# A change to a kernel

A Trainium2 kernel in raw Bass. Each change is traced through the code before it is run; then its result is given, and at the end why.

## The inputs

From the reference program:

~~~python
D_MODEL = 1024
BATCH = 1
SEQ = 512
DEPTH = 1
CHUNK = 64
Q_BLOCK = 128
MIX_WIDTH = D_MODEL
CONV_CH = MIX_WIDTH // 2
CONV_K = 31
N_HEADS = 8
V_HEAD_DIM = (MIX_WIDTH - CONV_CH) // N_HEADS
QK_NOPE_DIM = 64
QK_ROPE_DIM = 32
QK_HEAD_DIM = QK_NOPE_DIM + QK_ROPE_DIM
Q_LORA_RANK = D_MODEL // 4
KV_LORA_RANK = D_MODEL // 8
ROPE_THETA = 10000.0
IN_WIDTH = 2 * CONV_CH + Q_LORA_RANK + KV_LORA_RANK + QK_ROPE_DIM
N_GROUPS = 4
EXPERTS_PER_GROUP = 8
N_EXPERTS = N_GROUPS * EXPERTS_PER_GROUP
TOP_K = 2
D_EXPERT = D_MODEL // 4
EPS = 1e-6
DEPTH_2 = 2
HEAD_DIM = 64
SWA_Q_HEADS = 8
SWA_KV_HEADS = 2
SWA_G = SWA_Q_HEADS // SWA_KV_HEADS
DSA_Q_HEADS = 8
DSA_KV_HEADS = 1
DSA_G = DSA_Q_HEADS // DSA_KV_HEADS
IDX_HEADS = 8
IDX_DIM = 32
TOPK_MAX = 256
WINDOW = 128
BLOCK = 128
PLE_DIM = 256
MIX_WIDTH_2 = (SWA_Q_HEADS + DSA_Q_HEADS) * HEAD_DIM
D_FF = -(-(8 * D_MODEL) // (3 * 256)) * 256
DN_ALPHA = (2 * DEPTH_2) ** 0.25
DN_BETA = (8 * DEPTH_2) ** -0.25
NEG = -1e30
def setup_inputs(seed=0):
    out = dict(first_inputs(seed))
    for name, value in second_inputs(seed + 1).items():
        if name != "x":
            out[name + "_2"] = value
    return out
def setup_inputs(seed=0):
    import zlib
    import numpy as np
    out = dict(_drawn_inputs(seed))
    spreads = {}
    factors = {'b_ada': 4.89,
     'norm_mix': 8.0,
     'conv_b': 8.0,
     'conv_ln_g': 8.0,
     'conv_ln_b': 8.0,
     'q_a_norm': 8.0,
     'kv_a_norm': 8.0,
     'q_norm': 8.0,
     'k_norm': 8.0,
     'norm_ffn': 7.461,
     'b_group': 64.0,
     'b_expert': 8.0,
     'attn_sinks_2': 8.0,
     'idx_k_g_2': 64.0,
     'idx_k_b_2': 64.0}
    for name, (base, spread) in spreads.items():
        noise = np.random.default_rng([zlib.crc32(name.encode()), seed]).standard_normal(out[name].shape)
        drawn = base * np.exp(spread * noise) if base else spread * noise
        out[name] = __import__('jax').numpy.asarray(drawn.astype(out[name].dtype))
    for name, factor in factors.items():
        out[name] = (out[name] * factor).astype(out[name].dtype)
    return out
~~~

## The kernel

This version passes the check below. Parts that the changes do not touch are left out, as marked.

~~~python
from contextlib import ExitStack
import numpy as np
import concourse.bass as bass
from concourse import mybir
P = 128
F32, F32R, BF16, I32 = mybir.dt.float32, mybir.dt.float32r, mybir.dt.bfloat16, mybir.dt.int32
ALU = mybir.AluOpType
ACT = mybir.ActivationFunctionType
AX = mybir.AxisListType.X
S, D = 512, 1024
T, C8 = S // P, D // P
CONV, TAPS = 512, 31
MC = CONV // P
PAD = TAPS - 1
NH, NOPE, ROPE, VD = 8, 64, 32, 64
QK = NOPE + ROPE
QR, KR = D // 4, D // 8
LAT = QR + KR + ROPE
# ... lines 19 to 37 left out
ARENA = 53200
CREDIT = 4
THETA = 10000.0
TWO_PI = [6.28125, 0.0019350051879882812, 3.0199159819567e-07]
DN_SLOTS = 6
ROUND = 12582912.0
QA, KA, VA, QB, KB, VB, QI, KI, WI = 0, 512, 640, 768, 1280, 1344, 1408, 1664, 1696
IN_CUTS = [(QI, IN2), (QA, KA), (KA, QB), (QB, KB), (KB, QI)]
TURNED = [("qi", 0), ("qi", 1), ("ki", 0), ("qa", 0), ("qa", 1), ("qa", 2), ("qa", 3), ("ka", 0), ("ka", 1),
          ("kb", 0), ("qb", 0), ("qb", 1), ("qb", 2), ("qb", 3)]
WINDOWED = [*range(1, T), 0]
UNITS = [(kind, t, h) for kind, t in [("a", t) for t in WINDOWED[:-1]] + [("b", t) for t in WINDOWED] + [("a", 0)] for h in range(8)]
# ... lines 50 to 55 stand in the diff
    def __init__(self, before=None):
        self.before = before or [0] * 8
        self.uses = [0] * 8
        self.where = {}
        self.next = 0
    def take(self, key, bank=None, among=8):
        if bank is None:
            bank = self.next % among
            self.next = bank + 1
        self.where[key] = (bank, self.uses[bank])
        self.uses[bank] += 1
class Chain:
    def __init__(self, eng, sem):
        self.eng, self.sem, self.n = eng, sem, 0
    def mark(self, ins):
        ins.then_inc(self.sem, 1)
        self.n += 1
    def settle(self):
        self.eng.wait_ge(self.sem, self.n)
    def link(self, ins):
        self.mark(ins)
        self.settle()
# ... lines 78 to 80 left out
def plan_first():
    b = Banks()
    for j in range(4):
        b.take(("ada", j))
# ... lines 85 to 87 left out
        b.take(("hT", c))
    for m in range(MC):
        b.take(("val", m))
        b.take(("gate", m))
    for t in range(T):
        b.take(("lat", t))
    for n in range(3):
        b.take(("latT", n))
    for t in range(T):
        for half in range(2):
            b.take(("q", t, half))
# ... lines 99 to 105 stand in the diff
    b.next = 0
    for t in range(T):
        b.take(("o", t), bank=6 + t % 2)
        for h in range(NH):
            b.take(("s", t, h), among=6)
            b.take(("pT", t, h), among=6)
    b.next = 0
    for j in range(4):
        b.take(("oT", j))
    b.take(("mean",))
    b.take(("var",))
# ... lines 117 to 187 left out
    pe.matmul(ps, xh, wh, start=start, stop=False)
    pe.matmul(ps, xh, wl, start=False, stop=False)
    return pe.matmul(ps, xl, wh, start=False, stop=stop)
def build(nc, i, out, stop=None):
    ctx = ExitStack()
    with ctx:
# ... lines 194 to 202 left out
        def at(off, *shape, dt=F32):
            n = int(np.prod(shape))
            ap = arena[:, off:off + n]
            if dt == BF16:
                ap = arena[:, off:off + n // 2].bitcast(BF16)
            elif dt == I32:
                ap = ap.bitcast(I32)
            if len(shape) == 2:
                return ap.rearrange("p (a b) -> p a b", a=shape[0])
            if len(shape) == 3:
                return ap.rearrange("p (a b c) -> p a b c", a=shape[0], b=shape[1])
            if len(shape) == 4:
                return ap.rearrange("p (a b c d) -> p a b c d", a=shape[0], b=shape[1], c=shape[2])
            return ap
# ... lines 217 to 223 left out
        def sem(name):
            return ctx.enter_context(nc.semaphore(name))
# ... lines 226 to 228 left out
        ident = new(P)
        ones = new(P)
# ... lines 231 to 242 left out
        spare = new(2)
        first_small = cursor[0]
        c_in = new(C8)
        c_silu = new(C8)
        b_ada = new(6, C8)
        g_mix = new(C8)
        g_ffn = new(C8)
        mod = new(4, C8)
        conv_w = new(MC, TAPS)
        conv_b = new(MC)
        cln_g = new(MC)
        cln_b = new(MC)
        qa_g = new(2)
        kva_g = new(1)
# ... lines 257 to 262 left out
        r_q = new(2, T)
# ... lines 264 to 287 left out
        gate_f = new(D)
        cursor[0] += -cursor[0] % 8
        X = new(T, D)
        H = new(T, D)
        HT = new(C8, S)
        base = cursor[0]
        rt0 = base
        ada_w = [at(base, C8, 512), at(base + 4096, C8, 512)]
        w_out = at(base, C8, D)
        off = base + 8192
        w_in = at(off, C8, IN1)
# ... lines 299 to 304 stand in the diff
        w_kv = at(off, NH * (NOPE + VD))
        off += NH * (NOPE + VD)
        w_route = at(off, C8, NG + NE)
        off += C8 * (NG + NE)
        U = at(off, MC, PAD + S)
        off += MC * (PAD + S)
        DW = at(off, MC, S)
        mod_row0 = at(off, 2048)
        off += MC * S
        LATB = at(off, T, LAT)
        tap_rows = at(off, CONV)
# ... lines 316 to 327 stand in the diff
        sqs = at(off, NH, QK)
        stat = at(off, 2, 512)
        xtmp = at(off + 1024, 2, 512)
        off += 2048
        assert off <= ARENA, off
        H0 = cursor[0] - C8 * S - T * D
        Q = at(H0, T, NH, QK)
        rope_t = QT.rearrange("p h n -> p (h n)")[:, 0:4 * T * NH * 16].rearrange("p (k n) -> p k n", k=4)
        O = at(H0, T, NH * VD)
        mixT = HT
        ring = [at(base + n * SLOT, C8, 2, FE) for n in range(4)]
# ... lines 339 to 341 left out
        off = base + 4 * SLOT
# ... lines 343 to 443 left out
        class Use:
            def __init__(self, banks):
                self.b = banks
            def begin(self, pe, key, i=0):
                n, u = self.b.where[key]
                if self.b.before[n] + u > 0:
                    pe.wait_ge(bank_free[n], self.b.before[n] + u + i * self.b.uses[n])
                return bank[n]
            def full(self, ins, key):
                ins.then_inc(bank_full[self.b.where[key][0]], 1)
            def read(self, eng, key, i=0):
                n, u = self.b.where[key]
                eng.wait_ge(bank_full[n], self.b.before[n] + u + 1 + i * self.b.uses[n])
                return bank[n]
            def free(self, ins, key):
                ins.then_inc(bank_free[self.b.where[key][0]], 1)
            def evacuated(self, eng, key, i=0):
                n, u = self.b.where[key]
                eng.wait_ge(bank_free[n], self.b.before[n] + u + 1 + i * self.b.uses[n])
            def all_evacuated(self, eng, keys, i=0):
                last = {self.b.where[key][0]: key for key in sorted(keys, key=lambda k: self.b.where[k][1])}
                for key in last.values():
                    self.evacuated(eng, key, i)
        u1 = Use(b1)
# ... lines 468 to 473 left out
                self.n += 1
            def wait(self, eng, layer, k):
                eng.wait_ge(self.sem, layer * self.per + k)
        s_x = sem("x_loaded")
        s_small = sem("small_loaded")
        s_c = sem("c_loaded")
        s_ada = [sem("ada_loaded0"), sem("ada_loaded1")]
        s_win = sem("w_in_loaded")
        s_wq = sem("w_q_loaded")
        s_wout = sem("w_out_loaded")
        s_const = sem("constants")
# ... lines 485 to 490 stand in the diff
        s_modrow = sem("mod_row_done")
        s_mod = sem("mod_done")
        s_sig = sem("gate_sigmoid")
        s_conv = sem("conv_taps_done")
        s_cent = sem("conv_centred")
        s_csq = sem("conv_squared")
        s_cstd = sem("conv_std")
        s_cnorm = sem("conv_normalised")
        s_yconv = sem("conv_out")
        s_angle = sem("angles")
        s_trig = sem("trig_done")
        s_latss = sem("latent_sums")
        s_latr = sem("latent_rstd")
        s_latn = sem("latents_normalised")
# ... lines 505 to 606 left out
        def _(sp):
            sp.dma_start(c_in, i["c"].rearrange("b (p c) -> (b p) c", c=C8)).then_inc(s_c, 16)
            def load_ada(j):
                if j >= 2:
                    u1.evacuated(sp, ("ada", j - 2))
                sp.dma_start(ada_w[j % 2], i["w_ada"][0, :, j * 512:(j + 1) * 512]
# ... lines 613 to 623 left out
            for n in (10, 11):
                u1.evacuated(sp, ("ada", n))
# ... lines 626 to 642 left out
            for c in range(C8):
                u1.evacuated(sp, ("xsT", 0, c))
# ... lines 645 to 712 left out
        small = [
# ... lines 714 to 718 left out
            (g_ffn, i["norm_ffn"][0].rearrange("(p c) -> p c", c=C8)),
            (qa_g, i["q_a_norm"][0].rearrange("(c p) -> p c", p=P)),
            (kva_g, i["kv_a_norm"][0].rearrange("(c p) -> p c", p=P)),
# ... lines 722 to 730 left out
        ]
        small += [(tap_rows[0:TAPS], i["conv_w"][0])]
        SMALL = 16 * len(small)
        @block.gpsimd
        def _(pool):
            own = Chain(pool, link_pool)
            for k, (dst, src) in enumerate(small):
                pool.dma_start(dst, src, allow_slow_non_contiguous=True).then_inc(s_small, 16)
            own.mark(pool.memset(ident, 0.0))
            own.mark(pool.memset(ones, 1.0))
            own.mark(pool.memset(before_me, 1.0))
            own.mark(pool.memset(chunk_mask, 0.0))
            own.mark(pool.memset(own_mask, 0.0))
            own.mark(pool.memset(prev_mask, 0.0))
            own.mark(pool.memset(half_neg, -0.5))
            own.mark(pool.memset(eps_col, EPS))
            own.mark(pool.memset(U[:, :, 0:PAD], 0.0))
            own.settle()
            own.mark(pool.affine_select(ident, ident, [[-1, P]], ALU.not_equal, 1.0, base=0, channel_multiplier=1))
            own.mark(pool.affine_select(before_me, before_me, [[1, P]], ALU.is_gt, 0.0, base=0, channel_multiplier=-1))
            own.mark(pool.memset(chunk_mask[0:CHUNK, CHUNK:P], NEG))
            own.mark(pool.affine_select(own_mask, own_mask, [[-1, P]], ALU.is_ge, NEG, base=0, channel_multiplier=1))
            own.mark(pool.affine_select(prev_mask, prev_mask, [[1, P]], ALU.is_gt, NEG, base=0, channel_multiplier=-1))
            own.settle()
            pool.tensor_copy(ident_b, ident).then_inc(s_const, 1)
            pool.wait_ge(s_ss, T)
            own.link(pool.tensor_scalar(rstd, ss, 1.0 / D, EPS, ALU.mult, ALU.add))
            pool.tensor_tensor(rstd, rstd, half_neg, ALU.pow).then_inc(s_rstd, 1)
            pool.wait_ge(s_latss, 2 * T)
            own.mark(pool.tensor_scalar(r_q[:, 0], ss_q[:, 0], 1.0 / QR, EPS, ALU.mult, ALU.add))
            own.mark(pool.tensor_scalar(r_q[:, 1], ss_q[:, 1], 1.0 / KR, EPS, ALU.mult, ALU.add))
            own.settle()
            pool.tensor_tensor(r_q[:, 0], r_q[:, 0], half_neg, ALU.pow).then_inc(s_latr, 1)
            pool.tensor_tensor(r_q[:, 1], r_q[:, 1], half_neg, ALU.pow).then_inc(s_latr, 1)
            pool.wait_ge(s_x1, T)
# ... lines 766 to 769 left out
            own.settle()
# ... lines 771 to 785 left out
            u1.evacuated(pool, ("slots",))
# ... lines 787 to 800 left out
            own.settle()
# ... lines 802 to 819 left out
        def _(act):
            own = Chain(act, link_act)
            act.wait_ge(s_c, 16)
            act.activation(c_silu, c_in, ACT.Silu).then_inc(s_silu, 1)
# ... lines 824 to 830 left out
            for j in range(4):
                ps = u1.read(act, ("ada", j))
                u1.free(act.copy(mod_row0[:, j * 512:(j + 1) * 512], ps[:]), ("ada", j))
# ... lines 834 to 838 left out
            for m in range(MC):
                ps = u1.read(act, ("gate", m))
                if m >= 2:
                    u1.evacuated(act, ("val", m - 2))
                u1.free(act.activation(sig[:, m % 2], ps[:], ACT.Sigmoid), ("gate", m))
            for t in range(T):
                ps = u1.read(act, ("lat", t))
                u1.free(act.copy(LATB[:, t], ps[:, 0:LAT]), ("lat", t))
                u1.evacuated(act, ("lat", t))
                if t:
                    act.wait_ge(s_latss, 2 * t)
                act.activation(junk[:, 0:QR], LATB[:, t, 0:QR], ACT.Square, accum_out=ss_q[:, 0, t:t + 1]).then_inc(s_latss, 1)
                act.wait_ge(s_latss, 2 * t + 1)
                act.activation(junk[:, 0:KR], LATB[:, t, QR:QR + KR], ACT.Square, accum_out=ss_q[:, 1, t:t + 1]).then_inc(s_latss, 1)
            for t in range(T):
                for half in range(2):
                    hs = slice(4 * half, 4 * half + 4)
                    ps = u1.read(act, ("q", t, half))
                    u1.free(act.copy(Q[:, t, hs], ps[:, 0:384].rearrange("p (h d) -> p h d", d=QK)), ("q", t, half))
                    ps = u1.read(act, ("kv", t, half))
                    kv = ps[:].rearrange("p (h d) -> p h d", d=NOPE + VD)
# ... lines 860 to 870 stand in the diff
            n = 0
            for t in range(T):
                for h in range(NH):
                    w = (t + 1) * P
                    act.wait_ge(s_negmax, n + 1)
                    if n >= 3:
                        u1.evacuated(act, ("pT",) + divmod(n - 3, NH))
                    ps = u1.read(act, ("s", t, h))
                    ins = act.activation(Pr[:, n % 3, 0:w], ps[:, 0:w], ACT.Exp, bias=nmx[:, t, h:h + 1],
                                         scale=QK ** -0.5, accum_out=lsum[:, t, h:h + 1])
                    u1.free(ins, ("s", t, h))
                    n += 1
            for j in range(4):
                ps = u1.read(act, ("oT", j))
                u1.free(act.copy(mixT[:, 4 + j], ps[:]), ("oT", j))
            for m in range(MC):
# ... lines 887 to 892 left out
            for m in range(MC):
# ... lines 894 to 918 left out
            def copy_at(n, s):
                act.wait_ge(m_at, n + 1 + CREDIT)
                act.wait_ge(m_y, n - 2 + 1 + CREDIT)
                act.copy(AT[:, s % 2], bank[2 + s % 2][:, 0:2 * P].rearrange("p (c m) -> p c m", c=2)).then_inc(m_atc, 1)
            def copy_y(n, it, s):
                act.wait_ge(m_y, n + 1 + CREDIT)
                act.wait_ge(m_st[s], SCATTERED + 16 * it)
                act.copy(Y[:, s, 512:], bank[5 + 2 * (s % 2)][:]).then_inc(m_yb, 1)
# ... lines 927 to 942 left out
            with act.Fori(0, LAYERS) as l:
                own.restart()
                def take_in(t, j):
                    a, b = IN_CUTS[j]
                    ps = u2.read(act, ("in", t, j), l)
                    u2.free(act.copy(PJ[:, t, a:b], ps[:, 0:b - a]), ("in", t, j))
                def take_turned(key, dst):
                    ps = u2.read(act, key, l)
                    u2.free(act.copy(dst, ps[:]), key)
                def take_tile(kind, t):
                    for half in range(2):
                        ps = u2.read(act, (kind, t, half), l)
                        u2.free(act.copy(HT[:, 4 * half:4 * half + 4, t * P:(t + 1) * P], ps[:].rearrange("p (c m) -> p c m", c=4)),
                                (kind, t, half))
                def split_x1(t):
                    for half in range(2):
                        ps = u2.read(act, ("x1T", t, half), l)
                        y_xhi.inc(act.copy(HT_hi[:, 4 * half:4 * half + 4, t * P:(t + 1) * P], ps[:].rearrange("p (c m) -> p c m", c=4)))
                def gate_up_high(it, s):
# ... lines 962 to 964 left out
                    act.copy(gu_hi[s], gu[s]).then_inc(f_hi, 1)
# ... lines 966 to 970 left out
                def down_high(f):
# ... lines 972 to 974 left out
                    act.copy(dn_hi[f % 2], w_dn[:, f % DN_SLOTS])
                    act.wait_ge(f_a, l * FC + f + 1 + CREDIT)
                    y_dhi.inc(act.copy(a_hi[f % 2], aT[:, f]))
# ... lines 978 to 994 left out
                own.mark(act.activation(spare, eps_col, ACT.Exp))
# ... lines 996 to 1001 left out
                def take_pt(n):
# ... lines 1003 to 1007 left out
                    u2.free(act.copy(PT2[:, n % 3, 0:w], ps[:, 0:w]), ("pT", kind, t, h))
                for n, (kind, t, h) in enumerate(UNITS):
# ... lines 1010 to 1012 left out
                    if n >= 4:
                        u2.evacuated(act, ("pT",) + UNITS[n - 4], l)
# ... lines 1015 to 1034 left out
                for c in range(C8):
                    y_ghi.inc(act.copy(pg_hi[:, c], w_pg[:, c]))
# ... lines 1037 to 1057 left out
                    ff_silu(it, 0)
                    gate_up_high(it + 1, 0)
                    ff_silu(it, 1)
                gate_up_high(FC // 2 - 1, 1)
                ff_silu(FC // 2 - 1, 0)
                for f in range(2):
                    down_high(f)
                ff_silu(FC // 2 - 1, 1)
                for f in range(2, FC):
                    down_high(f)
                own.settle()
        @block.vector
# ... lines 1070 to 1076 stand in the diff
                for t in range(T):
                    own.mark(dve.tensor_scalar(sin[:, t], freqs[:, f0:f0 + n], pos[:, blk, t:t + 1], None, ALU.mult))
                own.settle()
                own.link(dve.tensor_scalar(cos, sin, 1 / (2 * np.pi), ROUND, ALU.mult, ALU.add))
                own.link(dve.tensor_scalar(cos, cos, -ROUND, None, ALU.add))
                for part in TWO_PI:
                    own.link(dve.scalar_tensor_tensor(sin, cos, -part, sin, ALU.mult, ALU.add))
                own.link(dve.tensor_scalar(sin, sin, 3.1415925, -3.1415925, ALU.min, ALU.max))
                own.link(dve.tensor_scalar(cos, sin, -1.0, None, ALU.mult))
                own.link(dve.tensor_tensor(cos, cos, sin, ALU.min))
                own.mark(dve.tensor_scalar(cos, cos, float(np.pi / 2), None, ALU.add))
            angles(trig[:, 0, 0], trig[:, 0, 1], 0, 0, 16)
            angles(trig[:, 1, 0], trig[:, 1, 1], 1, 0, 16)
            angles(trig64[:, 0], trig64[:, 1], 1, 16, 32)
            own.settle()
            dve.tensor_copy(ss_q[:, 0, 0:1], pos[:, 0, 0:1]).then_inc(s_angle, 1)
            ps = u1.read(dve, ("taps",))
            u1.free(dve.tensor_copy(conv_w, ps[:, 0:MC * 32].rearrange("p (m k) -> p m k", m=MC)[:, :, 0:TAPS]), ("taps",))
            dve.wait_ge(s_rstd, 1)
            for t in range(T):
                dve.tensor_scalar(H[:, t], X[:, t], rstd[:, t:t + 1], None, ALU.mult).then_inc(s_xhat, 1)
            def modulation(n, gain):
                ps = u1.read(dve, ("modT", n))
                pm = ps[:, 0:2 * C8].rearrange("p (v c) -> p v c", v=2)
                own.link(dve.tensor_tensor(mod[:, 2 * n:2 * n + 2], pm, b_ada[:, 3 * n:3 * n + 2], ALU.add))
                u1.free(dve.tensor_scalar(mod[:, 2 * n + 1], mod[:, 2 * n + 1], 1.0, None, ALU.add), ("modT", n))
                u1.evacuated(dve, ("modT", n))
                dve.tensor_tensor(mod[:, 2 * n + 1], mod[:, 2 * n + 1], gain, ALU.mult).then_inc(s_mod, 1)
            modulation(0, g_mix)
            dve.wait_ge(s_mod, 1)
            for c in range(1, C8, 2):
# ... lines 1108 to 1126 stand in the diff
                    own.mark(dve.tensor_scalar(DW[:, m], U[:, m, 0:S], conv_w[:, m, 0:1], conv_b[:, m:m + 1], ALU.mult, ALU.add))
                    return
                own.settle()
                ins = dve.scalar_tensor_tensor(DW[:, m], U[:, m, k:k + S], conv_w[:, m, k:k + 1], DW[:, m], ALU.mult, ALU.add)
                if k < TAPS - 1:
# ... lines 1132 to 1139 stand in the diff
                    u1.evacuated(dve, ("q", t, half))
                own.link(dve.tensor_copy(K[:, t, :, NOPE:], LATB[:, t, LAT - ROPE:].unsqueeze(1).broadcast_to([P, NH, ROPE])))
                for n, B in ((0, Q), (1, K)):
                    own.link(dve.tensor_tensor(sqs, B[:, t], B[:, t], ALU.mult))
# ... lines 1144 to 1152 stand in the diff
                for t in range(T):
                    own.mark(dve.tensor_tensor(B[:, t], B[:, t], hr[:, n, t].unsqueeze(2).broadcast_to([P, NH, QK]), ALU.mult))
                own.settle()
                for t in range(T):
                    own.mark(dve.tensor_tensor(B[:, t], B[:, t], g.unsqueeze(1).broadcast_to([P, NH, QK]), ALU.mult))
                own.settle()
                x1, x2 = B[:, :, :, NOPE:NOPE + 16], B[:, :, :, NOPE + 16:]
                cos, sin = (trig[:, 0, k].unsqueeze(2).broadcast_to([P, T, NH, 16]) for k in range(2))
                r = [rope_t[:, k].rearrange("p (t h d) -> p t h d", t=T, h=NH) for k in range(4)]
                dve.wait_ge(s_trig, 1)
                for k, (x, f) in enumerate(((x1, cos), (x2, sin), (x1, sin), (x2, cos))):
                    own.mark(dve.tensor_tensor(r[k], x, f, ALU.mult))
                own.settle()
# ... lines 1166 to 1178 stand in the diff
            def weighted(eng, n):
                t, h = divmod(n, NH)
                if h == NH - 1:
                    u1.read(eng, ("o", t))
                else:
                    eng.wait_ge(s_pv, t * (NH - 1) + h + 1)
            def row_max(n):
                t, h = divmod(n, NH)
                ps = u1.read(dve, ("s", t, h))
                own.link(dve.tensor_reduce(mx[:, t, h:h + 1], ps[:, 0:(t + 1) * P], AX, ALU.max))
                dve.tensor_scalar(nmx[:, t, h:h + 1], mx[:, t, h:h + 1], -(QK ** -0.5), None, ALU.mult).then_inc(s_negmax, 1)
# ... lines 1190 to 1195 left out
            def take_o(t):
                u1.evacuated(dve, ("s", t, NH - 1))
                own.link(dve.reciprocal(rl[:, t], lsum[:, t]))
                ps = u1.read(dve, ("o", t))
                u1.free(dve.tensor_tensor(O[:, t].rearrange("p (h d) -> p h d", d=VD), ps[:].rearrange("p (h d) -> p h d", d=VD),
                                          rl[:, t].unsqueeze(2).broadcast_to([P, NH, VD]), ALU.mult), ("o", t))
            for n in range(T * NH + 3):
                if n < T * NH:
                    row_max(n)
                for k in (2 * n, 2 * n + 1):
                    if k < 2 * TAPS:
                        conv(2 + k // TAPS, k % TAPS)
# ... lines 1208 to 1213 left out
            for m in range(MC):
                dve.scalar_tensor_tensor(DW[:, m], ps[:], -1.0 / CONV, DW[:, m], ALU.mult, ALU.add).then_inc(s_cent, 1)
            dve.wait_ge(s_cent, MC)
            u1.free(dve.memset(mx[:, 0, 0:1], 0.0), ("mean",))
            u1.evacuated(dve, ("var",))
            own.link(dve.reciprocal(stat[:, 1], stat[:, 0]))
            for m in range(MC):
                dve.tensor_tensor(DW[:, m], DW[:, m], stat[:, 1], ALU.mult).then_inc(s_cnorm, 1)
            for t in range(T):
# ... lines 1223 to 1228 left out
                for half in range(2):
                    cs = slice(512 * half, 512 * half + 512)
                    u1.evacuated(dve, ("mix", t, half))
# ... lines 1232 to 1236 left out
                own.settle()
# ... lines 1238 to 1247 left out
            for t in range(T):
                u1.evacuated(dve, ("logit", t))
            u1.evacuated(dve, ("mix", T - 1, 1))
            dve.wait_ge(s_fill, 16)
            def wide(x, n):
                return x.unsqueeze(2).broadcast_to([P, T, n])
            def first_max(vals, n, top, onehot):
                own.link(dve.tensor_reduce(top, vals, AX, ALU.max))
                own.link(dve.tensor_tensor(onehot, vals, wide(top, n), ALU.is_equal))
                own.link(dve.tensor_tensor(onehot, onehot, ramp[:, 0:n].unsqueeze(1).broadcast_to([P, T, n]), ALU.mult))
                own.link(dve.tensor_reduce(ered[:, :, 7], onehot, AX, ALU.max))
# ... lines 1259 to 1262 left out
            sel = gsel.unsqueeze(3).broadcast_to([P, T, NG, EPG])
# ... lines 1264 to 1266 left out
            own.settle()
# ... lines 1268 to 1275 left out
            own.link(dve.tensor_reduce(ered[:, :, 3], gexp, AX, ALU.add))
# ... lines 1277 to 1284 left out
            own.settle()
            u1.free(dve.tensor_copy(cnt, ps[:, T * NE:T * NE + NE]), ("rank",))
            u1.evacuated(dve, ("rank",))
            own.link(dve.tensor_copy(pre[0], cnt))
            k = 0
            for d in (1, 2, 4, 8, 16):
                own.mark(dve.tensor_copy(pre[1 - k][:, 0:d], pre[k][:, 0:d]))
                own.mark(dve.tensor_tensor(pre[1 - k][:, d:], pre[k][:, d:], pre[k][:, 0:NE - d], ALU.add))
                own.settle()
                k = 1 - k
            own.link(dve.tensor_tensor(off_e, pre[k], cnt, ALU.subtract))
            for w, start in enumerate((off_e, slot0)):
                own.link(dve.tensor_tensor(tmp32, rank, start.unsqueeze(1).broadcast_to([P, T, NE]), ALU.add))
                for k in range(2):
                    own.link(dve.tensor_tensor(ML, tmp32, OH[k], ALU.mult))
                    own.link(dve.tensor_reduce(dest_f[:, w, :, k], ML, AX, ALU.add))
# ... lines 1301 to 1304 left out
            own.settle()
            own.mark(dve.tensor_copy(win[:, 0:T * NE], win_f.rearrange("p t e -> p (t e)")))
            own.mark(dve.memset(win[:, T * NE:], 0))
            own.link(dve.tensor_reduce(rounds_f, tmp32, AX, ALU.max))
            own.link(dve.tensor_reduce(ered[:, 0, 6:7], rounds_f, AX, ALU.add))
# ... lines 1310 to 1345 left out
            own.settle()
            def stats(t):
                for half in range(2):
                    own.mark(dve.bn_stats(bst[:, t, half], X[:, t, 512 * half:512 * half + 512]))
                own.settle()
                return dve.bn_aggr(bag[:, t], bst[:, t])
            def normalise(t, gain, shift, rstd_ready):
                own.link(dve.scalar_tensor_tensor(X[:, t], X[:, t], bag[:, t, 0:1], gain, ALU.subtract, ALU.mult))
# ... lines 1354 to 1367 left out
            own.settle()
            with dve.Fori(0, LAYERS) as l:
# ... lines 1370 to 1372 left out
                own.settle()
                def rotate(src, dst, cos, sin, heads, half, copies=1):
                    r = [rt[:, k, 0:T * heads * half].rearrange("p (t h d) -> p t h d", t=T, h=heads) for k in range(4)]
                    c, s_ = (x.unsqueeze(2).broadcast_to([P, T, heads, half]) for x in (cos, sin))
# ... lines 1377 to 1379 left out
                    own.settle()
                    for n in range(copies):
                        for k, op, lo in ((0, ALU.subtract, 0), (2, ALU.add, half)):
                            ins = dve.tensor_tensor(dst[n][:, :, :, lo:lo + half], r[k], r[k + 1], op)
# ... lines 1384 to 1386 left out
                    own.settle()
# ... lines 1388 to 1390 left out
                for t in range(T):
                    u2.evacuated(dve, ("in", t, 0), l)
                for t in range(T):
                    own.mark(dve.bn_stats(bst[:, t, 0], PJ[:, t, KI:KI + IXD]))
                own.settle()
# ... lines 1396 to 1400 left out
                own.settle()
# ... lines 1402 to 1409 left out
                own.settle()
                for p, op in ((ix_g, ALU.mult), (ix_b, ALU.add)):
                    own.link(dve.tensor_tensor(PJ[:, :, KI:KI + IXD], PJ[:, :, KI:KI + IXD], p.unsqueeze(1).broadcast_to([P, T, IXD]), op))
                rotate(heads_of(KI, 1, IXD), [KID[:, :, n:n + 1] for n in range(4)], c16, s16, 1, 16, copies=4)
                n = 0
                for t in range(1, T):
                    w = (t + 1) * P
                    for h in range(IXH):
                        u2.evacuated(dve, ("ix", t, h), l)
# ... lines 1419 to 1428 left out
                own.settle()
# ... lines 1430 to 1452 left out
                def row_max(n):
# ... lines 1454 to 1456 left out
                    own.link(dve.tensor_reduce(mx2[:, kk, t, h:h + 1], ps[:, 0:width(n)], AX, ALU.max))
# ... lines 1458 to 1466 left out
                def take_o(kind, t):
                    kk = 0 if kind == "a" else 1
                    u2.evacuated(dve, ("s", kind, t, 7), l)
# ... lines 1470 to 1474 left out
                    u2.free(dve.tensor_tensor(O2[:, kk, t].rearrange("p (h d) -> p h d", d=HD), ps[:].rearrange("p (h d) -> p h d", d=HD),
                                              rl2[:, kk, t].unsqueeze(2).broadcast_to([P, 8, HD]), ALU.mult), ("o", kind, t))
# ... lines 1477 to 1498 left out
                def ff_product(it, s):
                    n = l * FC + it * 2 + s
                    dve.wait_ge(f_s, n + 1 + CREDIT)
                    dst = aT[:, bass.ds(it * 2 + s, 1)].rearrange("p a n -> p (a n)")
                    dve.tensor_tensor(dst, SF[:, s], bank[2 * s + 1][:], ALU.mult).then_inc(f_a, 1)
# ... lines 1504 to 1526 left out
                for t in range(T):
                    for half in range(2):
                        u2.evacuated(dve, ("pg", t, half), l)
# ... lines 1530 to 1535 left out
                own.settle()
# ... lines 1537 to 1550 left out
                own.settle()
                dve.wait_ge(d_ln2, 32 * (l + 1))
                for t in range(T):
                    for half in range(2):
                        cs = slice(512 * half, 512 * half + 512)
                        ps = u2.read(dve, ("dn", t, half), l)
                        u2.free(dve.tensor_tensor(X[:, t, cs], X[:, t, cs], ps[:], ALU.add), ("dn", t, half))
                    u2.all_evacuated(dve, [("dn", t, half) for half in range(2)], l)
                    y_est.inc(stats(t))
                    y_est.wait(dve, l, t + 1)
                    normalise(t, lnG, lnB, lambda: y_ers.wait(dve, l, t + 1)).then_inc(layer_in, 1)
        @block.tensor
        def _(pe):
# ... lines 1564 to 1590 stand in the diff
                ins = pe.transpose(ps[:, m * 32:m * 32 + TAPS], tap_rows[0:TAPS, m * P:(m + 1) * P], ident[0:TAPS, 0:TAPS])
            u1.full(ins, ("taps",))
            mod_cols(0, mod_row0)
            pe.wait_ge(s_xhat, T)
            for c in range(C8):
                turn(("hT", c), [H[:, t, c::C8] for t in range(T)])
            for c in range(C8):
                u1.evacuated(pe, ("hT", c))
            pe.wait_ge(s_win, 16)
            for m in range(MC):
                for kind, c0 in (("val", 0), ("gate", CONV)):
                    ps = u1.begin(pe, (kind, m))
                    for c in range(C8):
                        ins = pe.matmul(ps[:], w_in[:, c, c0 + m * P:c0 + (m + 1) * P], HT[:, c], start=c == 0, stop=c == C8 - 1)
                    u1.full(ins, (kind, m))
            for t in range(T):
                ps = u1.begin(pe, ("lat", t))
                for c in range(C8):
                    ins = pe.matmul(ps[:, 0:LAT], HT[:, c, t * P:(t + 1) * P], w_in[:, c, 2 * CONV:], start=c == 0, stop=c == C8 - 1)
                u1.full(ins, ("lat", t))
            pe.wait_ge(s_latn, 2 * T)
            for n in range(3):
                turn(("latT", n), [LATB[:, t, n * P:(n + 1) * P] for t in range(T)])
            for n in range(3):
                u1.evacuated(pe, ("latT", n))
            pe.wait_ge(s_wq, 32)
            for t in range(T):
                ts = slice(t * P, (t + 1) * P)
                for half in range(2):
                    ps = u1.begin(pe, ("q", t, half))
                    for c in range(2):
                        ins = pe.matmul(ps[:, 0:384], latT[:, c, ts], w_q[:, c, 384 * half:384 * half + 384], start=c == 0, stop=c == 1)
                    u1.full(ins, ("q", t, half))
                    ps = u1.begin(pe, ("kv", t, half))
# ... lines 1625 to 1631 stand in the diff
                turn(("kT", h), [K[:, t, h] for t in range(T)])
            def scores(n):
                t, h = divmod(n, NH)
                u1.evacuated(pe, ("qT", h))
                u1.evacuated(pe, ("kT", h))
                w = (t + 1) * P
                ps = u1.begin(pe, ("s", t, h))
                pe.matmul(ps[:, 0:w], QT[0:QK, h, t * P:w], KT[0:QK, h, 0:w], start=True, stop=False)
                u1.full(pe.matmul(ps[:, t * P:w], ident_b, chunk_mask, start=False, stop=True), ("s", t, h))
            def turn_p(n):
                t, h = divmod(n, NH)
                u1.evacuated(pe, ("s", t, h))
                turn(("pT", t, h), [Pr[:, n % 3, k * P:(k + 1) * P] for k in range(t + 1)])
            def values(n):
                t, h = divmod(n, NH)
                u1.evacuated(pe, ("pT", t, h))
                ps = u1.begin(pe, ("o", t)) if h == 0 else bank[u1.b.where[("o", t)][0]]
                for k in range(t + 1):
                    ins = pe.matmul(ps[:, h * VD:(h + 1) * VD], PT[:, n % 3, k * P:(k + 1) * P], V[:, k, h * VD:(h + 1) * VD],
                                    start=k == 0, stop=k == t)
                if h == NH - 1:
                    u1.full(ins, ("o", t))
# ... lines 1654 to 1662 left out
            for j in range(4):
                for t in range(T):
                    u1.evacuated(pe, ("o", t))
                turn(("oT", j), [O[:, t, j * P:(j + 1) * P] for t in range(T)])
            ps = u1.begin(pe, ("mean",))
            pe.wait_ge(s_conv, MC)
            for m in range(MC):
                ins = pe.matmul(ps[:], ones, DW[:, m], start=m == 0, stop=m == MC - 1)
            u1.full(ins, ("mean",))
            ps = u1.begin(pe, ("var",))
            for m in range(MC):
                pe.wait_ge(s_csq, m + 1)
                ins = pe.matmul(ps[:], ones, stat[:, m % 2], start=m == 0, stop=m == MC - 1)
                if m < MC - 1:
                    ins.then_inc(s_csum, 1)
            u1.full(ins, ("var",))
            pe.wait_ge(s_wout, 64)
            pe.wait_ge(s_yconv, MC)
            for j in range(4):
                u1.evacuated(pe, ("oT", j))
            for t in range(T):
                for half in range(2):
                    ps = u1.begin(pe, ("mix", t, half))
# ... lines 1686 to 1688 left out
                    u1.full(ins, ("mix", t, half))
# ... lines 1690 to 1692 left out
            for c in range(C8):
                u1.evacuated(pe, ("h2T", c))
            for t in range(T):
                ps = u1.begin(pe, ("logit", t))
                for c in range(C8):
                    ins = pe.matmul(ps[:, 0:NG + NE], HT[:, c, t * P:(t + 1) * P], w_route[:, c], start=c == 0, stop=c == C8 - 1)
                u1.full(ins, ("logit", t))
            pe.wait_ge(s_masks, 1)
            ps = u1.begin(pe, ("rank",))
            for t in range(T):
                for k in range(t):
                    pe.matmul(ps[:, t * NE:(t + 1) * NE], ones, MM[:, k], start=k == 0, stop=False)
                pe.matmul(ps[:, t * NE:(t + 1) * NE], before_me, MM[:, t], start=t == 0, stop=True)
            for t in range(T):
                ins = pe.matmul(ps[:, T * NE:T * NE + NE], ones, MM[:, t], start=t == 0, stop=t == T - 1)
            u1.full(ins, ("rank",))
# ... lines 1709 to 1716 left out
            for g in range(2):
                for c in range(C8):
                    u1.evacuated(pe, ("xsT", g, c))
# ... lines 1720 to 1726 left out
            def turn_a(n, s):
                pe.wait_ge(m_a, n + 1 + CREDIT)
                pe.wait_ge(m_atc, n - 2 + 1 + CREDIT)
                for c in range(2):
                    ins = pe.transpose(bank[2 + s % 2][:, c * P:(c + 1) * P], A[:, s % 2, c::2], ident)
# ... lines 1732 to 1756 left out
            with pe.Fori(0, LAYERS) as l:
                def turn2(key, pieces):
                    ps = u2.begin(pe, key, l)
                    for n, x in enumerate(pieces):
                        ins = pe.transpose(ps[0:x.shape[-1], n * P:(n + 1) * P], x, ident)
                    u2.full(ins, key)
# ... lines 1763 to 1765 left out
                def project(t, j):
                    a, b = IN_CUTS[j]
                    pe.wait_ge(d_in2[j], 16 * (l + 1))
                    ps = u2.begin(pe, ("in", t, j), l)
                    for c in range(C8):
                        ins = pe.matmul(ps[:, 0:b - a], HT[:, c, t * P:(t + 1) * P], w_in2[j][:, c], start=c == 0, stop=c == C8 - 1)
                    u2.full(ins, ("in", t, j))
# ... lines 1773 to 1791 left out
                for t in range(1, T):
                    for h in range(IXH):
                        w = (t + 1) * P
                        p0 = IXD * (h % 4)
                        ps = u2.begin(pe, ("ix", t, h), l)
                        u2.full(pe.matmul(ps[:, 0:w], turned["qi", h // 4][p0:p0 + IXD, t * P:w], turned["ki", 0][p0:p0 + IXD, 0:w],
# ... lines 1798 to 1806 left out
                def scores(n):
# ... lines 1808 to 1814 left out
                    if kind == "b" and t == 1 and h % 2 == 0:
                        u2.evacuated(pe, ("qb", h // 2), l)
                    ps = u2.begin(pe, ("s", kind, t, h), l)
# ... lines 1818 to 1825 left out
                    u2.full(ins, ("s", kind, t, h))
                def turn_p(n):
                    key = UNITS[n]
                    u2.evacuated(pe, ("s",) + key, l)
                    turn2(("pT",) + key, [Pr2[:, n % 4, k * P:(k + 1) * P] for k in range(width(n) // P)])
                def values(n):
                    kind, t, h = UNITS[n]
                    nk = width(n) // P
                    u2.evacuated(pe, ("pT", kind, t, h), l)
                    ps = u2.begin(pe, ("o", kind, t), l) if h == 0 else bank[b2.where[("o", kind, t)][0]]
# ... lines 1836 to 1839 left out
                    if h == 7:
                        u2.full(ins, ("o", kind, t))
# ... lines 1842 to 1858 left out
                for j in range(C8):
                    u2.evacuated(pe, ("oT", j), l)
                pe.wait_ge(d_o2, 16 * (l + 1))
                for t in range(T):
                    for half in range(2):
                        ps = u2.begin(pe, ("mix", t, half), l)
                        for m in range(C8):
                            ins = pe.matmul(ps[:], HT[:, m, t * P:(t + 1) * P], w_o2[:, m, 512 * half:512 * half + 512], start=m == 0, stop=m == C8 - 1)
                        u2.full(ins, ("mix", t, half))
# ... lines 1868 to 1874 left out
                for t in range(T):
                    for half in range(2):
                        ps = u2.begin(pe, ("pp", t, half), l)
                        for c in range(2):
                            ins = pe.matmul(ps[:], pT[:, c, t * P:(t + 1) * P], w_pp[:, c, 512 * half:512 * half + 512], start=c == 0, stop=c == 1)
                        u2.full(ins, ("pp", t, half))
# ... lines 1881 to 1884 left out
                for t in range(T):
                    for half in range(2):
                        ps = u2.begin(pe, ("pg", t, half), l)
# ... lines 1888 to 1891 left out
                        u2.full(ins, ("pg", t, half))
# ... lines 1893 to 1906 left out
                for f in range(FC):
                    y_dlo.wait(pe, l, f + 1)
                    for t in range(T):
                        for half in range(2):
                            key = ("dn", t, half)
                            ps = u2.begin(pe, key, l) if f == 0 else bank[b2.where[key][0]]
# ... lines 1913 to 1915 left out
                            if f == FC - 1:
                                u2.full(ins, key)
# ... lines 1918 to 1926 left out
    ins = {k: nc.dram_tensor(k, a.shape, mybir.dt.from_np(a.dtype), kind="ExternalInput").ap() for k, a in arrays.items()}
# ... lines 1928 to 1930 left out
~~~

## The check

Each version is built for the chip and then run in the instruction-level simulator with its race detector on. The run must end, and the outputs must be finite and agree with the reference within bounds. A version can fail by a data race, a semaphore race, a deadlock, NaN or inf, wrong values, a read of memory that it has not written, or a refusal by the build. The simulator fills memory that was never written with NaN and refuses most reads of bytes that still belong to an earlier tile. The race detector takes semaphore waits and drains, with what follows from them, as order. Queue order serves between TensorE's matmuls and transposes, except in the row-tile case below; on another engine it does not order a compute instruction's write after an earlier compute instruction's read, whatever the distance. It also counts as data races, when nothing orders them, two engines on one PSUM bank and 32-partition quadrant, reads included; two matmuls from different row tiles of one tiling mode into one bank and quadrant; and two Pool instructions in which different Q7 cores both read or both write the same 16 partitions, the cores being counted from each operand's start partition. A wait on an engine's compute instruction covers its earlier compute instructions. Most reads of SBUF or PSUM bytes last written under another tensor's name are refused, padding included.

## Change 1, to the kernel above

~~~diff
--- before.py
+++ after.py
@@ -50,6 +50,7 @@
 TURN_AT = {8 * (T - 1) - 5 + n: 9 + n for n in range(5)}
 TAKEN = -3e38
 PICKS = KTOP // 8
+EARLY_TAPS = (0, 15, 30, 46, 62)
 PICKS_A, PICKS_B, PICKS_C = 24, 26, 27
 PICK_AT = [n for n in range(6, 38) if n % 3]
 class Banks:
@@ -99,7 +100,11 @@
             b.take(("kv", t, half))
     for j in range(4, 12):
         b.take(("ada", j))
+        if j in (6, 7):
+            b.take(("gate_row", j - 2))
     b.take(("modT", 1))
+    for j in (10, 11):
+        b.take(("gate_row", j))
     for h in range(NH):
         b.take(("qT", h))
         b.take(("kT", h))
@@ -299,6 +304,8 @@
         QT = at(off, NH, S)
         KT = at(off + NH * S, NH, S)
         V = at(off + 2 * NH * S, T, NH * VD)
+        mod_row1 = at(off + NH * S, 2048)
+        gate_part = at(off + 2 * NH * S + T * NH * VD, 2, 512)
         off += C8 * IN1
         w_q = at(off, 2, NH * QK)
         off += 2 * NH * QK
@@ -316,12 +323,12 @@
         latT = at(off + T * LAT, 3, S)
         Pr = at(off, 3, S)
         PT = at(off + 3 * S, 3, S)
-        mod_row1 = at(off, 2048)
         off += T * LAT + 3 * S
         K = at(off, T, NH, QK)
         off += T * NH * QK
-        c_wide = at(off, C8, P)
-        off += C8 * P
+        c_wide = at(off, C8, 32)
+        four_rows = at(off + C8 * 32, P)
+        off += C8 * 32 + P
         junk = at(off, 256)
         off += 256
         sig = at(off, 2, 512)
@@ -485,6 +492,7 @@
         s_apart = sem("apart")
         s_silu = sem("c_silu_done")
         s_cw = sem("c_wide_done")
+        s_four = sem("row_selector_done")
         s_ss = sem("square_sums")
         s_rstd = sem("rstd_done")
         s_xhat = sem("normalised")
@@ -860,11 +868,16 @@
                     own.mark(act.copy(K[:, t, hs, 0:NOPE], kv[:, :, 0:NOPE]))
                     u1.free(act.copy(V[:, t, 256 * half:256 * half + 256].rearrange("p (h d) -> p h d", d=VD),
                                      kv[:, :, NOPE:]), ("kv", t, half))
+            for j in range(4, 10):
+                ps = u1.read(act, ("ada", j))
+                dst = gate_part[:, j - 4] if j < 6 else mod_row1[:, (j - 6) * 512:(j - 5) * 512]
+                u1.free(act.copy(dst, ps[:]), ("ada", j))
             act.wait_ge(s_hss, 1)
             act.activation(hr, hss, ACT.Sqrt).then_inc(s_hstd, 1)
-            for j in (6, 7, 8, 9):
+            for j in (10, 11):
                 ps = u1.read(act, ("ada", j))
-                u1.free(act.copy(mod_row1[:, (j - 6) * 512:(j - 5) * 512], ps[:]), ("ada", j))
+                u1.read(act, ("gate_row", j - 6))
+                u1.free(act.copy(gate_part[:, j - 10], ps[:]), ("ada", j))
             for h in range(NH):
                 ps = u1.read(act, ("qT", h))
                 u1.free(act.copy(QT[0:QK, h], ps[0:QK, :]), ("qT", h))
@@ -1070,7 +1083,10 @@
         def _(dve):
             own = Chain(dve, link_dve)
             dve.wait_ge(s_silu, 1)
-            dve.tensor_copy(c_wide, c_silu.unsqueeze(2).broadcast_to([P, C8, P])).then_inc(s_cw, 1)
+            dve.tensor_copy(c_wide, c_silu.unsqueeze(2).broadcast_to([P, C8, 32])).then_inc(s_cw, 1)
+            dve.wait_ge(s_const, 1)
+            own.link(dve.tensor_reduce(spare[:, 0:1], ident[:, 0::32], AX, ALU.add))
+            dve.tensor_copy(four_rows, spare[:, 0:1].broadcast_to([P, P])).then_inc(s_four, 1)
             dve.wait_ge(s_small, SMALL)
             own.link(dve.tensor_copy(pos, pos_i))
             def angles(cos, sin, blk, f0, n):
@@ -1108,19 +1124,6 @@
                 ps = u1.read(dve, ("hT", c))
                 u1.free(dve.tensor_scalar(HT[:, c], ps[:], mod[:, 1, c:c + 1], mod[:, 0, c:c + 1],
                                           ALU.mult, ALU.add), ("hT", c))
-            for m in range(MC):
-                u1.evacuated(dve, ("gate", m))
-                ps = u1.read(dve, ("val", m))
-                ins = dve.tensor_tensor(U[:, m, PAD:], ps[:], sig[:, m % 2], ALU.mult)
-                u1.free(ins, ("val", m))
-            dve.wait_ge(s_latr, 2)
-            for t in range(T):
-                dve.tensor_scalar(LATB[:, t, 0:QR], LATB[:, t, 0:QR], r_q[:, 0, t:t + 1], None, ALU.mult).then_inc(s_latn, 1)
-                dve.tensor_scalar(LATB[:, t, QR:QR + KR], LATB[:, t, QR:QR + KR], r_q[:, 1, t:t + 1], None, ALU.mult).then_inc(s_latn, 1)
-            for n in range(3):
-                ps = u1.read(dve, ("latT", n))
-                gain = qa_g[:, n:n + 1] if n < 2 else kva_g
-                u1.free(dve.tensor_scalar(latT[:, n], ps[:], gain, None, ALU.mult), ("latT", n))
             def conv(m, k):
                 if k == 0:
                     u1.evacuated(dve, ("val", m))
@@ -1132,8 +1135,22 @@
                     own.mark(ins)
                 else:
                     ins.then_inc(s_conv, 1)
-            for k in range(TAPS):
-                conv(0, k)
+            for m in range(MC):
+                u1.evacuated(dve, ("gate", m))
+                ps = u1.read(dve, ("val", m))
+                ins = dve.tensor_tensor(U[:, m, PAD:], ps[:], sig[:, m % 2], ALU.mult)
+                u1.free(ins, ("val", m))
+                for k in range(EARLY_TAPS[m], EARLY_TAPS[m + 1]):
+                    conv(k // TAPS, k % TAPS)
+            own.settle()
+            dve.wait_ge(s_latr, 2)
+            for t in range(T):
+                dve.tensor_scalar(LATB[:, t, 0:QR], LATB[:, t, 0:QR], r_q[:, 0, t:t + 1], None, ALU.mult).then_inc(s_latn, 1)
+                dve.tensor_scalar(LATB[:, t, QR:QR + KR], LATB[:, t, QR:QR + KR], r_q[:, 1, t:t + 1], None, ALU.mult).then_inc(s_latn, 1)
+            for n in range(3):
+                ps = u1.read(dve, ("latT", n))
+                gain = qa_g[:, n:n + 1] if n < 2 else kva_g
+                u1.free(dve.tensor_scalar(latT[:, n], ps[:], gain, None, ALU.mult), ("latT", n))
             for t in range(T):
                 for half in range(2):
                     u1.evacuated(dve, ("kv", t, half))
@@ -1144,9 +1161,9 @@
                     own.link(dve.tensor_reduce(hss[:, n, t], sqs, AX, ALU.add))
             dve.tensor_scalar(hss, hss, 1.0 / QK, EPS, ALU.mult, ALU.add).then_inc(s_hss, 1)
             for j in (4, 5):
-                ps = u1.read(dve, ("ada", j))
+                ps = u1.read(dve, ("gate_row", j))
                 g = gate_a[:, (j % 2) * 512:(j % 2 + 1) * 512]
-                u1.free(dve.tensor_tensor(g, ps[:], g, ALU.add), ("ada", j))
+                u1.free(dve.tensor_tensor(g, ps[:], g, ALU.add), ("gate_row", j))
             dve.wait_ge(s_hstd, 1)
             own.link(dve.reciprocal(hr, hr))
             for n, (B, g) in enumerate(((Q, qn_g), (K, kn_g))):
@@ -1166,13 +1183,11 @@
                 own.mark(dve.tensor_tensor(x1, r[0], r[1], ALU.subtract))
                 dve.tensor_tensor(x2, r[2], r[3], ALU.add).then_inc(s_rot, 1)
             own.settle()
-            for k in range(TAPS):
-                conv(1, k)
+            modulation(1, g_ffn)
             for j in (10, 11):
-                ps = u1.read(dve, ("ada", j))
+                ps = u1.read(dve, ("gate_row", j))
                 g = gate_f[:, (j % 2) * 512:(j % 2 + 1) * 512]
-                u1.free(dve.tensor_tensor(g, ps[:], g, ALU.add), ("ada", j))
-            modulation(1, g_ffn)
+                u1.free(dve.tensor_tensor(g, ps[:], g, ALU.add), ("gate_row", j))
             for h in range(NH):
                 ps = u1.read(dve, ("kT", h))
                 u1.free(dve.tensor_copy(KT[0:QK, h], ps[0:QK, :]), ("kT", h))
@@ -1564,27 +1579,33 @@
             def ada(j):
                 ps = u1.begin(pe, ("ada", j))
                 pe.wait_ge(s_ada[j % 2], 16 * (j // 2 + 1))
-                for c in range(C8):
-                    ins = pe.matmul(ps[:], c_wide[:, c], ada_w[j % 2][:, c], start=c == 0, stop=c == C8 - 1)
+                for c in range(2):
+                    for k in range(4):
+                        ins = pe.matmul(ps[32 * k:32 * k + 32, :], c_wide[:, 2 * k + c], ada_w[j % 2][:, 2 * k + c], start=c == 0, stop=c == 1)
                 u1.full(ins, ("ada", j))
+            def gate_row(j):
+                u1.evacuated(pe, ("ada", j))
+                ps = u1.begin(pe, ("gate_row", j))
+                u1.full(pe.matmul(ps[:], four_rows, gate_part[:, j % 2], start=True, stop=True), ("gate_row", j))
             def mod_cols(n, row):
                 for j in range(4):
                     u1.evacuated(pe, ("ada", 6 * n + j))
                 ps = u1.begin(pe, ("modT", n))
                 for v in range(2):
                     for c in range(C8):
-                        ins = pe.matmul(ps[:, v * C8 + c:v * C8 + c + 1], row[0:1, v * D + c:v * D + D:C8],
-                                        ones[0:1, 0:1], start=True, stop=True)
+                        ins = pe.matmul(ps[:, v * C8 + c:v * C8 + c + 1], row[:, v * D + c:v * D + D:C8],
+                                        four_rows[:, 0:1], start=True, stop=True)
                 u1.full(ins, ("modT", n))
             def turn(key, pieces):
                 ps = u1.begin(pe, key)
                 for n, x in enumerate(pieces):
                     ins = pe.transpose(ps[0:x.shape[-1], n * P:(n + 1) * P], x, ident)
                 u1.full(ins, key)
-            pe.wait_ge(s_const, 1)
             pe.wait_ge(s_cw, 1)
             for j in range(4):
                 ada(j)
+            pe.wait_ge(s_const, 1)
+            pe.wait_ge(s_four, 1)
             pe.wait_ge(s_small, SMALL)
             ps = u1.begin(pe, ("taps",))
             for m in range(MC):
@@ -1625,7 +1646,11 @@
                     u1.full(pe.matmul(ps[:], latT[:, 2, ts], w_kv[:, 512 * half:512 * half + 512], start=True, stop=True), ("kv", t, half))
             for j in range(4, 12):
                 ada(j)
+                if j in (6, 7):
+                    gate_row(j - 2)
             mod_cols(1, mod_row1)
+            gate_row(10)
+            gate_row(11)
             for h in range(NH):
                 pe.wait_ge(s_rot, 2)
                 turn(("qT", h), [Q[:, t, h] for t in range(T)])
~~~

### Trace

1. Hunks in order.
 - EARLY_TAPS added: four ranges over taps 0 to 61.
 - Plan: `gate_row` 4 and 5 are taken after `ada` 6 and 7, and 10 and 11 after `modT` 1.
 - Arena: `mod_row1` moves to KT's start, `gate_part` goes behind V, `c_wide` shrinks to 8x32, `four_rows` is new.
 - Semaphore `s_four` is new.
 - ScalarE: copies `ada` 4 to 9 before the `s_hss` wait, and 10 and 11 after it.
 - VectorE: builds `four_rows`; conv taps move between the gated products; `gate_row` replaces `ada` as the gate source; `modulation(1)` moves ahead of gates 10 and 11.
 - TensorE: `ada` writes four 32-partition strips; `gate_row` and a full-K `mod_cols` are new; two waits move.

2. Space. IN1 is 1024+256+128+32 = 1440, so `w_in` holds 11520 floats. QT takes 0 to 4096, KT 4096 to 8192, V 8192 to 10240, and `gate_part` 10240 to 11264. `mod_row1` is 2048 floats, 4096 to 6144, inside KT. All of it fits in the dead `w_in`. The tail shrinks from 1024 to 256+128 = 384 floats, so this part of the arena needs less.

3. Does the strip product give the right sum? `ins = pe.matmul(ps[32 * k:32 * k + 32, :], c_wide[:, 2 * k + c], ...)` has a stationary operand [128,32] and a moving operand [128,512]. For c=0, chunks 0, 2, 4, 6 go to partitions 0, 32, 64, 96; for c=1, chunks 1, 3, 5, 7 follow. All eight chunks are used once. The output starts are legal column tiles, and every matmul has the full row tile, so the row-tile conflict does not arise.

4. Four groups are open at once in one bank: does `start` for k=1 clear strip 0? The Trainium skill's PSUM page says the zero region is the bank times the quadrants written, and groups in different quadrants are independent. With c=1, strip 0 still has its bits set and accumulates. All 128 partitions are written, so `act.copy(..., ps[:])` reads nothing stale.

5. Selector: `ident[:, 0::32]` picks columns 0, 32, 64, 96, whose row sum is 1 on those four partitions and 0 elsewhere. `own.link` waits before `four_rows` copies `spare`. The wait on `s_const` covers `ident`. For a fixed column, `four_rows.T @ gate_part` adds rows 0, 32, 64, 96, one replica per strip, on all 128 outputs. In `mod_cols`, lhsT is `row[:, v*D+c : v*D+D : 8]`, [128,128], and the moving operand is `four_rows[:, 0:1]`; the output is [128,1] with the same sum. The unselected rows are finite and multiplied by 0. TensorE waits `s_four` before `mod_cols(0)`.

6. `spare` is also written by ScalarE in the layer loop, `act.activation(spare, eps_col, ACT.Exp)`; that is long after TensorE and ScalarE consumed results of `s_four`. Any use in the omitted ScalarE lines cannot be judged.

7. ScalarE's writes over `w_in`: it reads `kv` 3,1 before `ada` 4. That matmul comes after every `lat` matmul on TensorE, whose matmuls complete in program order, so the `w_in` reads are over. `rope_t` covers floats 0 to 2048 of QT only, clear of `mod_row1`. KT is written by VectorE after `modulation(1)` read `modT` 1, whose full mark follows the last read of `mod_row1`.

8. Reuse of `gate_part`: j=4 writes slot 0; `gate_row(4)` waits `evacuated(ada 4)` and reads slot 0. For j=10 ScalarE first does `u1.read(act, ("gate_row", 4))`, so the read is done before slot 0 is rewritten. The same holds for 5 and 11 in slot 1. `gate_row(10)` waits for `ada` 10's copy. For j=6 to 9 the destinations are columns 0, 512, 1024, 1536 of `mod_row1`.

9. Deadlock? The bank order is a4 a5 a6 g4 a7 g5 a8 a9 a10 a11 m1 g10 g11 qT0, matching TensorE's issue order. a4 to a9, g4 and g5 take banks last held by q/kv, which ScalarE frees before them. a10 reuses a4's bank and a11 a5's, both freed before the `s_hss` wait. m1 reuses a6's bank. g10 reuses g4's, which VectorE frees after issuing `s_hss` and before it waits `s_hstd`. g11 reuses a7's bank, and qT0 g5's. ScalarE sends `s_hstd` before asking for a10. Nothing closes a cycle. Each `load_ada` from j=2 on waits for the product two back; products 4 to 9 are now freed earlier. `full` and `free` counts on one bank are serialised by `begin`, so no wait can be met by a foreign increment.

10. Early taps. m=0: taps 0 to 14 of conv 0. m=1: 15 to 29. m=2: k=30 ends conv 0 with `s_conv`, then k=31 to 45 are conv 1 taps 0 to 14. m=3: k=46 to 61 are conv 1 taps 15 to 30. conv 1 begins after U[:, 1] was made, and `conv(1, 0)` waits `evacuated(val 1)`. Each later tap settles its predecessor. Two `s_conv` increments come here and two in the score loop, making MC=4. `conv_w` was copied before `modulation(0)`, whose links cover it. The U padding comes before `s_const`.

11. Can the slower VectorE stream stall ScalarE for ever? Gate 2 waits for `val` 0, freed before taps 0 to 14 are issued; gate 3 waits for `val` 1. `lat` 0 waits for the bank of `val` 0 or another of that run, all freed in order; the taps wait on nothing from `lat`. DW overlays `mod_row0`, but VectorE has read `modT` 0 by then, so its matmuls are complete. `sqs` overlays `sig`: the `sig` reads precede marked taps, and `own.settle()` stands before the normalisation.

12. Is `four_rows` or `c_wide` overwritten before its last use? K ends below them, and `junk`, `sig`, `sqs` and `stat` lie above. `gate_row(11)` is the last reader, before the q/k transposes.

13. `modulation(1)` now precedes gates 10 and 11, as TensorE issues m1 before them. The gates add to `gate_f`, and `j % 2` gives halves 0 and 1.

14. Forecast: no fault is visible. The riskiest new access is ScalarE rewriting `gate_part` for j=10 while `gate_row(4)` could still read it; `u1.read(act, ("gate_row", j - 6))` closes it. The four interleaved groups rest on the per-quadrant zero region. What remains is unseen uses of `spare` and of the `w_in` tail.

Verdict before the run: it passes the check (chance of passing: 88 in 100).

### Result

The version passed the check. It also gave the right result on a Trainium2 chip.

## Why change 1 passed

A near version failed with a data race:

~~~text
RaceCondition: Serialization hazard (Pool instruction with Q7 core 2 writing SBUF partitions 32-47 then Pool instruction with Q7 core 0 writing SBUF partitions 32-47): the earlier instruction is Pool instruction #36 and engine Pool is only synchronized with Pool instructions through #32 when the current instruction issues; two Q7 cores both reading, or both writing, the same 16 SBUF partitions at the same time can corrupt data and hang the Pool engine (seen on trn2 hardware). Make the Pool engine wait for the earlier instruction's completion before it issues the current one.
Earlier instruction:
[cut]
~~~

From that version to this one:

~~~diff
--- before.py
+++ after.py
@@ -493,4 +493,5 @@
         s_silu = sem("c_silu_done")
         s_cw = sem("c_wide_done")
+        s_four = sem("row_selector_done")
         s_ss = sem("square_sums")
         s_rstd = sem("rstd_done")
@@ -750,5 +751,4 @@
             own.mark(pool.memset(own_mask, 0.0))
             own.mark(pool.memset(prev_mask, 0.0))
-            own.mark(pool.memset(four_rows, 0.0))
             own.mark(pool.memset(half_neg, -0.5))
             own.mark(pool.memset(eps_col, EPS))
@@ -758,6 +758,4 @@
             own.mark(pool.affine_select(before_me, before_me, [[1, P]], ALU.is_gt, 0.0, base=0, channel_multiplier=-1))
             own.mark(pool.memset(chunk_mask[0:CHUNK, CHUNK:P], NEG))
-            for k in range(4):
-                own.mark(pool.memset(four_rows[32 * k:32 * k + 1, :], 1.0))
             own.mark(pool.affine_select(own_mask, own_mask, [[-1, P]], ALU.is_ge, NEG, base=0, channel_multiplier=1))
             own.mark(pool.affine_select(prev_mask, prev_mask, [[1, P]], ALU.is_gt, NEG, base=0, channel_multiplier=-1))
@@ -1087,4 +1085,7 @@
             dve.wait_ge(s_silu, 1)
             dve.tensor_copy(c_wide, c_silu.unsqueeze(2).broadcast_to([P, C8, 32])).then_inc(s_cw, 1)
+            dve.wait_ge(s_const, 1)
+            own.link(dve.tensor_reduce(spare[:, 0:1], ident[:, 0::32], AX, ALU.add))
+            dve.tensor_copy(four_rows, spare[:, 0:1].broadcast_to([P, P])).then_inc(s_four, 1)
             dve.wait_ge(s_small, SMALL)
             own.link(dve.tensor_copy(pos, pos_i))
@@ -1605,4 +1606,5 @@
                 ada(j)
             pe.wait_ge(s_const, 1)
+            pe.wait_ge(s_four, 1)
             pe.wait_ge(s_small, SMALL)
             ps = u1.begin(pe, ("taps",))
~~~

The change needs a selector, `four_rows`, with ones on partitions 0, 32, 64 and 96. It could most easily have broken in how that selector is built. The near version built it on Pool with `pool.memset(four_rows[32 * k:32 * k + 1, :], 1.0)`.

By the message and the settled counting rule, Pool's cores are counted from each operand's start partition. For k=1 the operand starts at 32, so core 0 writes there. An unwaited earlier instruction starting at 0 used core 2 for partitions 32-47. The pair is likely `pool.memset(chunk_mask[0:CHUNK, CHUNK:P], NEG)` and the k=1 memset, with no `own.settle()` between them. The message names no tensors.

This version has no Pool write to `four_rows`. The printed Pool instructions left in that group all start at partition 0, so each core keeps its own partitions.

VectorE waits `s_const`, which Pool posts after settling `ident`. It then sums `ident[:, 0::32]`, whose rows give 1 on exactly those four partitions. `own.link` completes that sum before the copy reads `spare`. The Trainium skill's VectorE page says an unwaited same-engine dependent read can be stale. `pe.wait_ge(s_four, 1)` orders TensorE's first use.

The trace in hindsight. The forecast was right. Step 5 decided the selector: it checks `s_const`, the `own.link` on `spare` and the wait on `s_four`, though it never names the Pool hazard that the VectorE build avoids. Steps 3 and 4 close the four-strip product, and step 8 closes the reuse of `gate_part`. The recounts hold: 8 x 1440 = 11520, 256 + 128 = 384, and 15 + 15 + 16 + 16 = 62 taps. Step 1 is false in one detail: it says that two TensorE waits move, but only `pe.wait_ge(s_const, 1)` moves, and `pe.wait_ge(s_four, 1)` is new. Step 6, on other uses of `spare`, and step 9, on `load_ada`, touch left-out lines. The pass settles in the simulator the doubts about `spare` and the `w_in` tail; the separate chip run gave the right result.

To carry over. When a change builds a small constant on Pool with writes starting at partitions other than 0, check every unwaited neighbouring Pool instruction for another core on the same 16 partitions. If another engine builds it instead, check the wait on its source, the wait between its dependent steps and the wait before its first reader.
